# A change to a kernel

A Trainium2 kernel in raw Bass. Each change is traced through the code before it is run; then its result is given, and at the end why.

## The inputs

From the reference program:

~~~python
D_MODEL = 1024
BATCH = 1
SEQ = 512
DEPTH = 2
GRID_W = 64
CTX_LEN = 256
N_HEADS = 8
QK_NOPE = 64
QK_ROPE = 32
V_HEAD = 64
Q_LORA = 384
KV_LORA = 256
W_ATTN_IN = Q_LORA + KV_LORA + QK_ROPE
ATTN_SCALE = 1.0 / math.sqrt(QK_NOPE + QK_ROPE)
Q_BLOCK = 128
ROPE_THETA = 10000.0
FOURIER_GROUPS = 6
FOURIER_GROUP_W = 64
W_FOURIER = FOURIER_GROUPS * FOURIER_GROUP_W
SSM_GROUP_W = 16
SSM_GROUPS = 24
SSM_STATE = 64
W_SSM = SSM_GROUPS * SSM_GROUP_W
W_IN = W_ATTN_IN + W_FOURIER + W_SSM
N_BRANCH = 3
D_FF = 4 * D_MODEL
EPS = 1e-6
kernel_name = "hybrid_mla_fnet_s5_prefix_block"
~~~

The reference program's inputs, by name, type and shape:

~~~text
x: float32 [1, 512, 1024]
c: float32 [1, 1024]
ctx: float32 [1, 256, 1024]
c_ctx: float32 [1024]
ada_w: float32 [2, 1024, 6144]
ada_b: float32 [2, 6144]
ln1: float32 [2, 1024]
ln2: float32 [2, 1024]
w_in: float32 [2, 1024, 1440]
q_norm: float32 [2, 384]
w_uq: float32 [2, 384, 768]
kv_norm: float32 [2, 256]
w_ukv: float32 [2, 256, 1024]
ssm_a_re: float32 [2, 2, 24, 64]
ssm_a_im: float32 [2, 2, 24, 64]
ssm_log_step: float32 [2, 2, 24]
ssm_b_re: float32 [2, 2, 24, 64, 16]
ssm_b_im: float32 [2, 2, 24, 64, 16]
ssm_c_re: float32 [2, 2, 24, 16, 64]
ssm_c_im: float32 [2, 2, 24, 16, 64]
ssm_d: float32 [2, 384]
w_glu: float32 [2, 384, 384]
b_glu: float32 [2, 384]
w_br_attn: float32 [2, 512, 1024]
w_br_fourier: float32 [2, 384, 1024]
w_br_ssm: float32 [2, 384, 1024]
w_gate: float32 [2, 1024, 3072]
b_gate: float32 [2, 3072]
w_out: float32 [2, 1024, 1024]
w_mlp1: float32 [2, 1024, 4096]
w_mlp2: float32 [2, 4096, 1024]
final_norm: float32 [1024]
~~~

## The kernel

This version passes the check below. Parts that the changes do not touch are left out, as marked.

~~~python
from contextlib import ExitStack
import numpy as np
import concourse.bass as bass
from concourse import mybir
F32 = mybir.dt.float32
F32R = mybir.dt.float32r
ALU = mybir.AluOpType
ACT = mybir.ActivationFunctionType
AXX = mybir.AxisListType.X
P = 128
D = 1024
KD = D // P
LAT, CTX = 512, 256
TOK = LAT + CTX
DEPTH = 2
# ... lines 16 to 18 left out
KQ, KKV = QL // P, KVL // P
SCALE = 1.0 / float(np.sqrt(NOPE + ROPE))
GROUPS, GP, NS = 24, 16, 64
# ... lines 22 to 31 left out
N_IN, N_GATES, N_BRANCH, N_OUT, QUARTERS = 12, 24, 10, 8, 4
N_PAIRS = 4
GATES, BRANCHES = N_IN, N_IN + N_GATES + N_PAIRS
OUTS = BRANCHES + N_BRANCH
MLP = OUTS + N_OUT
N_TILES = MLP + QUARTERS * 16
ENDS = (2, 5, 9)
TURN = (0, 3, 1, 2)
def slots(l):
    before, between = 16, 5
# ... lines 42 to 45 left out
RAW_SLOTS, W_SLOTS = 2, 4
ADA_TILES = 48
# ... lines 48 to 51 left out
ADA_SPREAD = {(0, 2): (2, 7), (1, 1): (2, 7), (1, 2): (2, 5)}
# ... lines 53 to 55 left out
SG = GROUPS // S5_PARTS
# ... lines 57 to 66 left out
def ada_tile(row, k):
    return (k // 4) * 8 + 4 * row + k % 4 if row < 2 else row * KD + k
# ... lines 69 to 71 left out
        self.sem, self.book, self.new = sem, book, {}
        self.n, self.body, self.first = 0, None, 0
    def mark(self, key, by=1):
        self.n += by
        self.new[key] = (self.n, self.body)
        return by
    def at(self, key, turn=0):
        n, body = self.book.get(key, (1, None))
        if body is not None:
            n = turn * self.book["loop", body] + n
        return n
    def start_loop(self, name):
        self.body, self.first = name, self.n
# ... lines 85 to 89 left out
def build(nc, A, out, book):
    ctx = ExitStack()
    with ctx:
        BASE = 1152
        EXTRA, CONST = BASE, BASE + 15744
        RING = CONST + 8640
        HREG = RING + (RAW_SLOTS + 2 * W_SLOTS) * KD * P * 4
        REST = HREG + 2 * KD * TOK * 4
        def at(name, off, shape, dt=F32):
            return nc.alloc_sbuf_tensor_at(name, shape, dt, offset=off)
# ... lines 100 to 116 left out
        ident = part(4)
        ones = const("ones", [P, P])
        rope = const("rope", [P, TOK])
        ada = const("ada", [P, DEPTH, ADA_TILES, 2])
        gain = const("gain", [P, DEPTH, 2, KD, 2])
        fnorm = const("fnorm", [P, KD])
# ... lines 123 to 127 left out
        eps_col = const("eps_col", [P, 1])
# ... lines 129 to 134 left out
        whi = at("whi", RING + RAW_SLOTS * 4096, [P, W_SLOTS, KD * P], F32R)
        wlo = at("wlo", RING + (RAW_SLOTS + W_SLOTS) * 4096, [P, W_SLOTS, KD * P], F32R)
        hh = at("hh", HREG, [P, KD, TOK], F32R)
        hl = at("hl", HREG + KD * TOK * 4, [P, KD, TOK], F32R)
        def rest(name, off, shape, dt=F32):
            return at(name, REST + off, shape, dt)
# ... lines 141 to 160 left out
        dft_l = rest("dft_l", 89088, [P, LAT // P, 2, HL])
# ... lines 162 to 186 left out
        sqt = rest("sqt", 73728, [P, 2, TOK])
        sqa = rest("sqa", 79872, [P, TOK])
        root = rest("root", 6144, [P, TOK // 64])
        diag = rest("diag", 12288, [P, TOK])
        sq_s = rest("sq_s", 49152, [P, 2, TOK])
        rs_s = rest("rs_s", 15360, [P, TOK])
        rs_q = rest("rs_q", 110592, [P, TOK])
        midh = rest("midh", 0, [P, KD, TOK], F32R)
        midl = rest("midl", 24576, [P, KD, TOK], F32R)
        mr = rest("mr", 73728, [P, 2, TOK])
        ms = rest("ms", 79872, [P, 2, TOK])
        xo = rest("xo", 73728, [P, KD, LAT])
        class Tables:
            pass
        s5 = [Tables(), Tables()]
        L0, L1 = s5
        L0.abuf = rest("abuf0", 26496, [P, 24, GROUPS])
        L0.pw8 = rest("pw8_0", 28800, [P, CH + 1, 2, GROUPS])
        L0.p_in = rest("p_in0", 84992, [P, CH, 2, GROUPS])
# ... lines 206 to 209 left out
        L0.bin = [rest(f"bin0{j}", o, [P, 2, SG, CH, GP]) for j, o in enumerate((67584, 71680, 39936, 44032))]
        L0.t_in = [rest("t_in00", 82944, [P, SG * CH * GP]), at("t_in01", EXTRA + 4096, [P, SG * CH * GP])]
        L0.cz = [rest(f"cz0{j}", o, [P, 2, SG, CH + 2, GP]) for j, o in enumerate((75776, 55296, 60416))]
# ... lines 213 to 230 left out
        ada_first = [at(f"ada_first{j}", o, [P, D]) for j, o in enumerate(first_at)]
        ada_mixer = [at(f"ada_mixer{j}", o, [P, D]) for j, o in enumerate(
            [EXTRA + 4096 * j for j in range(3)])]
        ada_gap = [at(f"ada_gap{j}", o, [P, D]) for j, o in enumerate(
            [HREG + 6144 + 4096 * j for j in range(4)] + [HREG + 30720 + 4096 * j for j in range(4)]
            + [REST + 86016 + 4096 * j for j in range(6)] + [EXTRA, EXTRA + 4096])]
        ada_mlp = [at(f"ada_mlp{j}", EXTRA + 4096 * j, [P, D]) for j in range(2)]
# ... lines 238 to 241 left out
        ps = ctx.enter_context(nc.psum_tensor("ps", [P, 4, 1024], F32))
        def dram(name, shape):
            return nc.dram_tensor(name, shape, F32, kind="Internal").ap()
        bin_d = dram("bin_d", (P, GROUPS * 2 * P))
        cout_d = dram("cout_d", (DEPTH, P, GROUPS * 2 * P))
        toep_d = dram("toep_d", (DEPTH, P, GROUPS, P))
        zs_d = dram("zs_d", (DEPTH, 3, P, TOK))
# ... lines 249 to 252 left out
        def signal(name):
            signals.append(Signal(ctx.enter_context(nc.semaphore(name)), book.setdefault(name, {})))
            signals[-1].name = name
            return signals[-1]
# ... lines 257 to 265 left out
        w_used = signal("w_used")
# ... lines 267 to 280 left out
        sq_ready = signal("sq_ready")
        sq_used = signal("sq_used")
        sq_summed = signal("sq_summed")
        rms_ready = signal("rms_ready")
        rstd_ready = signal("rstd_ready")
        diag_ready = signal("diag_ready")
        rstd_spread = signal("rstd_spread")
# ... lines 288 to 345 left out
        os_lo = signal("os_lo")
        g_ready = signal("g_ready")
        g_stored = [signal(f"g_stored{u}") for u in range(3)]
        gl_in = [signal(f"gl_in{u}") for u in range(2)]
# ... lines 350 to 355 stand in the diff
        relu_ready = signal("relu_ready")
        midh_ready = signal("midh_ready")
        msq_ready = signal("msq_ready")
        midl_ready = signal("midl_ready")
        fin_ready = signal("fin_ready")
        out_stored = signal("out_stored")
# ... lines 362 to 365 left out
        def product(pe, p, w, kts, xh, xl, n, first, last):
            ins = None
            for i, (kw, kx) in enumerate(kts):
                for j, (ww, xx) in enumerate(((whi, xh), (whi, xl), (wlo, xh))):
                    for a, b in spans(n):
                        ins = pe.matmul(ps[:, p % 4, a:b], ww[:, w % W_SLOTS, kw * P:(kw + 1) * P],
                                        xx[:, kx, a:b], start=(first and i == 0 and j == 0),
                                        stop=(last and i == len(kts) - 1 and j == 2))
            return ins
        def high_step(pe, p, w, k, n):
            for ww in (whi, wlo):
                for a, b in spans(n):
                    pe.matmul(ps[:, p, a:b], ww[:, w % W_SLOTS, k * P:(k + 1) * P], hh[:, k, a:b],
                              start=(k == 0 and ww is whi), stop=False)
        def low_step(pe, p, w, k, n):
            for a, b in spans(n):
                ins = pe.matmul(ps[:, p, a:b], whi[:, w % W_SLOTS, k * P:(k + 1) * P], hl[:, k, a:b],
# ... lines 383 to 390 left out
        def pt_slot(l, h2, g):
            return ((TOK if l == 0 else LAT) // 256 * h2 + g + 1) % 2
        def wait_w(pe, t):
            pe.wait_ge(w_split.sem, 2 * (t + 1))
        def norm_pair(key):
            return 1 if key == (DEPTH, 1) else 3
        def pe_sums(pe, key, n, between=()):
            p = norm_pair(key)
            pe.wait_ge(sq_used.sem, sq_used.at((key, KD - 2)))
            for b in range(n // P):
                pe.matmul(ps[:, p, 2 * b:2 * b + 2], sqa[:, b * P:b * P + P], ones[:, 0:2],
                          start=(b == 0), stop=False, skip_group_check=True)
            for u in between:
                pe_ada(pe, u)
            pe.wait_ge(sq_ready.sem, sq_ready.at((key, KD - 1)))
            for b in range(n // P):
                ins = pe.matmul(ps[:, p, 2 * b:2 * b + 2], sqt[:, (KD - 1) % 2, b * P:b * P + P], ones[:, 0:2],
                                start=False, stop=True, skip_group_check=True)
            ins.then_inc(sq_summed.sem, sq_summed.mark(key))
        def pe_norm(pe, key, n):
            steps = [8 * i + u for i in ADA_GAPS.get(key, ()) for u in range(8)]
            first, second = ADA_SPREAD.get(key, (0, 0))
            pe_sums(pe, key, n, steps[:first])
            for u in steps[first:second]:
                pe_ada(pe, u)
            pe_spread(pe, key, n)
            for u in steps[second:]:
                pe_ada(pe, u)
        def pe_spread(pe, key, n):
            pe.wait_ge(diag_ready.sem, diag_ready.at(key))
            for a, b in spans(n):
                ins = pe.matmul(ps[:, norm_pair(key), a:b], ones[:, :], diag[:, a:b], start=True, stop=True)
            ins.then_inc(rstd_spread.sem, rstd_spread.mark(key))
        pick = ident[:, :].rearrange("p (j s) -> p j s", s=32)[:, :, 0:2]
# ... lines 425 to 440 left out
        def ada_slot(s):
# ... lines 442 to 447 left out
            s %= 8
            if i in ADA_MLP:
                return ada_mlp[s % 2], s % 2
            for blocks in ADA_GAPS.values():
# ... lines 452 to 457 stand in the diff
            w, slot = ada_slot(s)
            pe.wait_ge(ada_full[slot].sem, ada_full[slot].at(s | 1 if s < 8 * ADA_FIRST else s))
            for j in range(4):
                ins = pe.matmul(sums[32 * j:32 * j + 32], svec[:, u, :], w[:, 256 * j:256 * j + 256],
                                start=(u == 0), stop=(u == 7))
            ins.then_inc(ada_used.sem, ada_used.mark(s))
        def pe_turn(pe, i):
# ... lines 465 to 467 left out
            for q in range(2):
                ins = pe.matmul(o[:, q], rows[:, q * P:(q + 1) * P], pick, start=True, stop=True, skip_group_check=True)
# ... lines 470 to 476 left out
        def dve_ada(dve, i):
# ... lines 478 to 480 left out
            dve.tensor_tensor(ada[:, l, 8 * b:8 * b + 8, :].rearrange("p (j q) c -> p q j c", q=2), o,
                              ada_b[:, l, 8 * b:8 * b + 8].rearrange("p (j q) -> p q j", q=2).unsqueeze(3).to_broadcast(
                                  [P, 2, 4, 2]), ALU.add).then_inc(ada_ready.sem, ada_ready.mark(i))
            dve.wait_ge(ada_ready.sem, ada_ready.at(i))
        def dve_gain(dve, l, w, k0, k1):
            r0 = ada_tile((1, 4)[w], k0)
            dve.scalar_tensor_tensor(gain[:, l, w, k0:k1], ada[:, l, r0:r0 + k1 - k0, :], 1.0,
                                     ln[:, l, w, k0:k1].unsqueeze(2).to_broadcast([P, k1 - k0, 2]),
                                     ALU.add, ALU.mult).then_inc(ada_ready.sem, ada_ready.mark(("gain", l, w, k0)))
            dve.wait_ge(ada_ready.sem, ada_ready.at(("gain", l, w, k0)))
# ... lines 491 to 494 left out
        def pe_half(pe, l, h):
# ... lines 496 to 499 left out
            elif h >= 2:
# ... lines 501 to 569 left out
        def sines(act, l):
# ... lines 571 to 573 left out
            act.activation(abuf[:, 9, :], abuf[:, 7, :], ACT.Sin, scale=0.5).then_inc(
                prep_act.sem, prep_act.mark((l, "sin")))
        def pe_layer(pe, l):
# ... lines 577 to 579 left out
            def tile(i, p):
                wait_w(pe, t0 + i)
                product(pe, p, t0 + i, full, hh, hl, TOK if i < 6 else n, True, True).then_inc(
                    w_used.sem, w_used.mark(t0 + i))
            def first_tiles(tiles, k):
# ... lines 585 to 588 left out
                for i in tiles:
                    ins = low_step(pe, i, t0 + i, k, TOK)
                    if k == KD - 1:
                        ins.then_inc(w_used.sem, w_used.mark(t0 + i))
# ... lines 593 to 745 left out
            def project_q(h2, j, kts=range(KQ), p=None):
# ... lines 747 to 752 left out
                if kts[-1] == KQ - 1:
                    if j:
                        ins.then_inc(w_used.sem, w_used.mark(t0 + pair_tile(h2)))
# ... lines 756 to 816 left out
            def branch(seq):
# ... lines 818 to 828 left out
                first = ENDS[j] + 1 - len(xs)
                for i, (xh, xl, k) in enumerate(xs):
# ... lines 831 to 835 left out
                    if b % 8 == 7:
                        ins.then_inc(w_used.sem, w_used.mark(t))
# ... lines 838 to 922 left out
            for k in range(KD):
                pe.wait_ge(msplit_l.sem, msplit_l.at((l, k)))
                for m in range(3):
                    ins = product_step(pe, m, w + m, k, mh, ml, n)
                    if k == KD - 1:
                        ins.then_inc(w_used.sem, w_used.mark(w + m))
            for m in range(3, N_OUT):
                wait_w(pe, w + m)
                pe.wait_ge(x_add.sem, x_add.at((l, m - 3)))
                product(pe, m % 3, w + m, full, mh, ml, n, True, True).then_inc(w_used.sem, w_used.mark(w + m))
            pe_norm(pe, (l, 2), n)
            pe.wait_ge(x_add.sem, x_add.at((l, KD - 1)))
            base = t0 + MLP
            early = mlp_first(l)
            for t in range(QUARTERS * 16):
# ... lines 938 to 943 left out
                if t >= pairs:
# ... lines 945 to 947 left out
                    else:
                        pe.wait_ge(x_add.sem, x_add.at((l, "mlp", pq_, pm - KD)))
                wait_w(pe, base + t)
                if t == early - 1:
                    for k in range(KD):
                        pe.wait_ge(hi_ready.sem, hi_ready.at((l, 2, k)))
                        for i in range(early):
                            high_step(pe, i, base + i, k, n)
                        pe.wait_ge(lo_ready.sem, lo_ready.at((l, 2, k)))
                        for i in range(early):
                            ins = low_step(pe, i, base + i, k, n)
                            if k == KD - 1:
                                ins.then_inc(w_used.sem, w_used.mark(base + i))
                    if l:
                        pe_turn(pe, ADA_GAPS[1, 2][0])
                elif t >= early and m < KD:
                    product(pe, t % pairs, base + t, full, hh, hl, n, True, True).then_inc(
                        w_used.sem, w_used.mark(base + t))
                elif m == KD:
                    for k in range(KD):
# ... lines 968 to 973 stand in the diff
                if l == 0:
                    step = t - MLP_ADA
                    if 0 <= step <= MLP_STEPS and step % 8 == 0:
                        for i in ADA_MLP[step // 8 - 1:step // 8] if step else ADA_GAPS[0, 2]:
# ... lines 978 to 983 left out
                    if t == MLP_OUT:
                        pe.wait_ge(prep_act.sem, prep_act.at((1, "bin", 2 * S5_PARTS - 1)))
                    if MLP_OUT <= t < MLP_OUT + 2 * S5_PARTS and (t - MLP_OUT) % 2 == 0:
                        pe_kernels(pe, 1, (t - MLP_OUT) // 2)
# ... lines 988 to 994 stand in the diff
            pe.wait_ge(ones_ready.sem, ones_ready.at(1))
            pe.wait_ge(silu_ready.sem, silu_ready.at(0))
            for s in range(4):
                pe_ada(pe, s)
# ... lines 999 to 1005 left out
            for l in range(DEPTH):
                pe_layer(pe, l)
        w_main = A["w_main"]
        n_all = DEPTH * N_TILES
        @block.sync
        def _(sp):
# ... lines 1012 to 1029 left out
            for t in range(2, n_all):
# ... lines 1031 to 1033 left out
                late = t - (MLP + MLP_OUT + 6)
# ... lines 1035 to 1037 left out
                if t == BRANCHES + RAW_SLOTS - 1:
                    for u in range(3):
                        sp.wait_ge(g_stored[u].sem, g_stored[u].at((0, N_GATES - 3 + u)))
                    sp.wait_ge(w_used.sem, w_used.at(gate_tile(N_GATES - 1)))
# ... lines 1042 to 1046 left out
                if ahead in (OUTS, N_TILES - 8, N_TILES + OUTS):
                    key = (1, 1) if ahead == N_TILES - 8 else (ahead // N_TILES, 2)
                    if key == (1, 1):
                        sp.wait_ge(w_used.sem, w_used.at(N_TILES - 9))
# ... lines 1051 to 1067 left out
        def _(pool):
            def split(t0, u, i):
                pool.wait_ge(raw_full[u % 2].sem, i * 32 + 16 * (u // 2 + 1))
                if t0:
                    pool.wait_ge(w_used.sem, i * 4 + (u - 3))
                pool.sem_inc(w_turn.sem, 1)
                pool.tensor_scalar(whi[:, u, :], raw[:, u % 2, :], 1.0, 0.0, ALU.mult, ALU.add).then_inc(
                    w_split.sem, 1)
                pool.wait_ge(w_split.sem, i * 8 + (2 * u + 1))
                pool.tensor_tensor(wlo[:, u, :], raw[:, u % 2, :], whi[:, u, :].bitcast(F32), ALU.subtract).then_inc(
# ... lines 1078 to 1083 left out
        def act_square(act, key, n, k):
            l, w = key
            if w == 2:
                act.wait_ge(x_add.sem, x_add.at((l, k)))
            elif l:
                act.wait_ge(x_add.sem, x_add.at((l - 1, "mlp", QUARTERS - 1, k)))
            elif k % 2 == 0:
                act.wait_ge(x_part[k // 2].sem, x_part[k // 2].at(0))
            if k >= 2:
                act.wait_ge(sq_used.sem, sq_used.at((key, max(k - 2, 1))))
            act.activation(sqt[:, k % 2, 0:n], x[:, k, 0:n], ACT.Square).then_inc(
                sq_ready.sem, sq_ready.mark((key, k)))
        def act_squares(act, key, n):
            for k in range(KD):
                act_square(act, key, n, k)
        def act_root(act, key, n):
            act.wait_ge(sq_summed.sem, sq_summed.at(key))
            act.activation(root[:, 0:n // 64], ps[:, norm_pair(key), 0:n // 64], ACT.Sqrt, bias=eps_col[:, 0:1],
                           scale=1.0 / D).then_inc(rms_ready.sem, rms_ready.mark(key))
# ... lines 1103 to 1121 left out
        def act_layer(act, l):
# ... lines 1123 to 1145 left out
            def evacuate(i, dst, p):
                act.wait_ge(w_used.sem, w_used.at(l * N_TILES + i))
                m = TOK if i < 6 else n
                act.copy(dst[:, 0:m], pair(p, m)).then_inc(in_act.sem, in_act.mark((l, i)))
            def square(q, src, k, m):
                if k >= 2:
                    act.wait_ge(sn_used.sem, sn_used.at((l, q, k - 2)))
                act.activation(sq_s[:, k % 2, 0:m], src[:, k, 0:m], ACT.Square).then_inc(
# ... lines 1154 to 1166 left out
            def key_root():
                act.wait_ge(sn_used.sem, sn_used.at((l, 1, KKV - 1)))
                act.activation(rs_s[:, :], ps[:, 0, 0:TOK], ACT.Sqrt, bias=eps_col[:, 0:1],
                               scale=1.0 / (KKV * P)).then_inc(sn_root.sem, sn_root.mark((l, 1)))
            def shared_key():
                act.wait_ge(w_used.sem, w_used.at(l * N_TILES + 5))
# ... lines 1173 to 1182 left out
            def load_transforms():
                for dst, src in ((dft_l, "dft_l"), (dft_c, "dft_c"), (c64, "c64")):
                    act.dma_start(dst[:], A[src]).then_inc(dft_in.sem, dft_in.mark(l, 16))
# ... lines 1186 to 1243 left out
            def gate(k, p):
                m, j = divmod(k, 3)
                act.wait_ge(w_used.sem, w_used.at(l * N_TILES + gate_tile(k)))
# ... lines 1247 to 1249 left out
                act.activation(gt[:, k % 3, 0:n], pair(p, n), ACT.Tanh, bias=b_gate[:, l, b * KD + m:b * KD + m + 1],
                               scale=0.5).then_inc(g_ready.sem, g_ready.mark((l, k)))
# ... lines 1252 to 1263 left out
            act.activation(rs_q[:, 0:n], ps[:, 2, 0:n], ACT.Sqrt, bias=eps_col[:, 0:1], scale=1.0 / (KQ * P)).then_inc(
# ... lines 1265 to 1324 left out
            def copy_query(h2, j, p):
                if j:
                    act.wait_ge(w_used.sem, w_used.at(l * N_TILES + pair_tile(h2)))
# ... lines 1328 to 1332 left out
            for s, (what, k) in enumerate(order):
# ... lines 1334 to 1353 left out
                elif what == "glu":
# ... lines 1355 to 1357 left out
                    act.activation(yp[:, k, 0:n], ps[:, p, 0:n], ACT.Sigmoid, bias=b_glu[:, l, k:k + 1]).then_inc(
                        glu_sig.sem, glu_sig.mark((l, k)))
                    if k == 2:
                        for q, hi, src, kts, m in ((1, zkvh, zkv, KKV, TOK), (0, zqh, zq, KQ, n)):
                            act.wait_ge(sn_scale.sem, sn_scale.at((l, q)))
                            for i in range(kts):
                                act.copy(hi[:, i, 0:m], src[:, i, 0:m]).then_inc(z_hi.sem, z_hi.mark((l, q, i)))
# ... lines 1365 to 1377 left out
            for h2 in range(4):
# ... lines 1379 to 1387 left out
                def exponent(u):
# ... lines 1389 to 1392 left out
                    act.activation(pr[:, u % 3, a:TOK], ps[:, u % 2, a:TOK], ACT.Exp,
                                                      bias=nmx[:, u % 4:u % 4 + 1], scale=SCALE,
# ... lines 1395 to 1399 left out
                for u, (j, b) in enumerate(units):
                    if u + 1 < len(units):
                        exponent(u + 1)
                    if h2 == 1 and u < 6:
                        hi, src = ((osh, osm), (ofh, of))[u // 3]
                        if u == 3:
                            act.wait_ge(fr_evac.sem, fr_evac.at((l, 2)))
                        act.copy(hi[:, u % 3, 0:n], src[:, u % 3, 0:n]).then_inc(os_hi.sem, os_hi.mark((l, u)))
# ... lines 1408 to 1413 left out
                    k0 = 0 if b < 4 else 4
                    act.copy(pts[pt_slot(l, h2, g)][:, j, k0:6, q0:q0 + P],
                                              ps[:, 2, k0 * P:TOK].rearrange("p (k q) -> p k q", q=P)).then_inc(
# ... lines 1417 to 1439 left out
            base = l * N_TILES + MLP
            for t in range(QUARTERS * 16):
                q, m = divmod(t, 16)
                if m < KD:
                    act.wait_ge(w_used.sem, w_used.at(base + t))
# ... lines 1445 to 1449 left out
                    act.activation(midh[:, m, 0:n], mr[:, m % 2, 0:n], ACT.Square).then_inc(
# ... lines 1451 to 1465 left out
            act.wait_ge(msq_ready.sem, msq_ready.at((l, QUARTERS - 1, KD - 1)))
            act.wait_ge(midh_ready.sem, midh_ready.at((l, QUARTERS - 1, KD - 1)))
# ... lines 1468 to 1473 left out
        def _(act):
# ... lines 1475 to 1477 left out
            act.activation(sm[:, 0:1], eps_col[:, 0:1], ACT.Silu).then_inc(silu_ready.sem, silu_ready.mark("table"))
# ... lines 1479 to 1481 left out
            act_square(act, (0, 1), TOK, 0)
            act_square(act, (0, 1), TOK, 1)
            magnitudes(act, 0)
            act_square(act, (0, 1), TOK, 2)
            act_square(act, (0, 1), TOK, 3)
            sines(act, 0)
            act_square(act, (0, 1), TOK, 4)
            act_square(act, (0, 1), TOK, 5)
            act_square(act, (0, 1), TOK, 6)
            act_square(act, (0, 1), TOK, 7)
            act_root(act, (0, 1), TOK)
# ... lines 1493 to 1504 stand in the diff
                dve.wait_ge(sq_used.sem, sq_used.at((key, k - 1)))
            if k:
                dve.tensor_tensor(sqa[:, 0:n], sqt[:, 0, 0:n] if k == 1 else sqa[:, 0:n], sqt[:, k % 2, 0:n],
                                  ALU.add).then_inc(sq_used.sem, sq_used.mark((key, k)))
        def invert(dve, key, n):
            dve.wait_ge(rms_ready.sem, rms_ready.at(key))
            dve.reciprocal(root[:, 0:n // 64], root[:, 0:n // 64]).then_inc(rstd_ready.sem, rstd_ready.mark(key))
            dve.wait_ge(rstd_ready.sem, rstd_ready.at(key))
            shape = [P, n // P, P]
            dve.tensor_tensor(diag[:, 0:n].rearrange("p (b t) -> p b t", t=P), ident[:, :].unsqueeze(1).to_broadcast(shape),
                              root[:, 0:n // 64:2].unsqueeze(2).to_broadcast(shape), ALU.mult).then_inc(
                                  diag_ready.sem, diag_ready.mark(key))
        def dve_norm(dve, l, w, n, first=0, last=KD):
            def lo(k):
                dve.wait_ge(hi_ready.sem, hi_ready.at((l, w, k)))
                at_ = ada_tile(0 if w == 1 else 3, k)
                for s, (a, b) in enumerate(spans(n)):
                    ins = dve.scalar_tensor_tensor(hl[:, k, a:b], nt[:, k % 2, a:b], ada[:, l, at_, s:s + 1],
                                                   hh[:, k, a:b].bitcast(F32), ALU.add, ALU.subtract)
                ins.then_inc(lo_ready.sem, lo_ready.mark((l, w, k)))
            dve.wait_ge(rstd_spread.sem, rstd_spread.at((l, w)))
            for k in range(first, last):
                if k >= 2:
                    dve.wait_ge(lo_ready.sem, lo_ready.at((l, w, k - 2)))
                for s, (a, b) in enumerate(spans(n)):
                    ins = dve.scalar_tensor_tensor(nt[:, k % 2, a:b], x[:, k, a:b], gain[:, l, w - 1, k, s:s + 1],
                                                   ps[:, norm_pair((l, w)), a:b], ALU.mult, ALU.mult)
                ins.then_inc(nt_ready.sem, nt_ready.mark((l, w, k)))
                if k > first:
                    lo(k - 1)
            lo(last - 1)
        def rotate(dve, src, dst, part, n, key):
            dve.tensor_tensor(part[64:96, 0:n], src[64:96, 0:n], rope[64:96, 0:n], ALU.mult).then_inc(
                ropes.sem, ropes.mark((*key, 0)))
            dve.tensor_tensor(dst[0][64:96, 0:n], src[96:128, 0:n], rope[96:128, 0:n], ALU.mult).then_inc(
                ropes.sem, ropes.mark((*key, 1)))
            dve.wait_ge(ropes.sem, ropes.at((*key, 1)))
            dve.tensor_tensor(dst[0][64:96, 0:n], dst[0][64:96, 0:n], part[64:96, 0:n], ALU.add).then_inc(
# ... lines 1543 to 1546 left out
        def dve_layer(dve, l):
            n, ncl = (TOK, NC) if l == 0 else (LAT, NCL)
            order = slots(l)
            def inputs(i):
                dve.wait_ge(w_used.sem, w_used.at(l * N_TILES + i))
# ... lines 1552 to 1583 left out
            def scale(q, src, rs, kts, m):
                dve.wait_ge(sn_root.sem, sn_root.at((l, q)))
                dve.reciprocal(rs[:, 0:m], rs[:, 0:m]).then_inc(rstd_ready.sem, rstd_ready.mark((l, "s", q)))
                dve.wait_ge(rstd_ready.sem, rstd_ready.at((l, "s", q)))
# ... lines 1588 to 1607 left out
            def steps_apart(first, last):
                for c in range(first, last):
# ... lines 1610 to 1613 left out
                    dve.tensor_tensor(ss[:, c + 1], ss[:, c + 1], turned[:, 0], ALU.add).then_inc(
                        scan.sem, scan.mark((l, c, "sum")))
                    dve.wait_ge(scan.sem, scan.at((l, c, "sum")))
                    dve.tensor_tensor(ss[:, c + 1], ss[:, c + 1], turned[:, 1, ::-1, :], ALU.add).then_inc(
                        scan.sem, scan.mark((l, c)))
            def steps(first, last):
# ... lines 1620 to 1622 left out
                for c in range(first, last):
# ... lines 1624 to 1627 left out
                    dve.tensor_tensor(terms[:, 0], terms[:, 0], terms[:, 1, ::-1, :], ALU.add).then_inc(
                        scan.sem, scan.mark((l, c, "sum")))
                    dve.wait_ge(scan.sem, scan.at((l, c, "sum")))
                    dve.tensor_tensor(ss[:, c + 1], ss[:, c + 1], terms[:, 0], ALU.add).then_inc(
# ... lines 1632 to 1680 left out
            for i in range(3):
                dve.wait_ge(y_in[i].sem, y_in[i].at(l))
                y = yp[:, i, 0:n].rearrange("p (s c) -> p s c", s=CH)
                dve.scalar_tensor_tensor(y, zs[:, i, :, 0:ncl], ssm_d[:, l, i:i + 1], y, ALU.mult, ALU.add).then_inc(
# ... lines 1685 to 1701 left out
            for h2 in range(4):
                for j in range(2):
                    if j:
                        dve.wait_ge(w_used.sem, w_used.at(l * N_TILES + pair_tile(h2)))
# ... lines 1706 to 1724 left out
                for u, (j, b) in enumerate(units):
                    dve.wait_ge(exp_ready.sem, exp_ready.at((l, h2, u)))
                    c = u % 4
                    dve.reciprocal(rsm[:, c:c + 1], sm[:, c:c + 1]).then_inc(
# ... lines 1729 to 1735 left out
                    if h2 == 2 and u < 6:
                        hi, lo, src = ((osh, osl, osm), (ofh, ofl, of))[u // 3]
# ... lines 1738 to 1751 left out
            def branch_ready(m, j):
                b = 10 * m + ENDS[j]
                if b % 8 == 7:
                    dve.wait_ge(w_used.sem, w_used.at(l * N_TILES + BRANCHES + b // 8))
                else:
                    dve.wait_ge(br_done.sem, br_done.at((l, m, j)))
            for m in range(KD):
                dve.wait_ge(gl_in[m % 2].sem, gl_in[m % 2].at((l, m)))
                for j in range(3):
# ... lines 1761 to 1765 left out
                    dve.scalar_tensor_tensor((acc, tmp, tmp)[j][:, 0:n], gl[m % 2][:, j, 0:n], 1.0,
                                             pair(3 * m + j, n), ALU.add, ALU.mult).then_inc(
                                                 br_dve.sem, br_dve.mark((l, m, j)))
                    if j == 1:
                        dve.wait_ge(br_dve.sem, br_dve.at((l, m, 1)))
                        dve.tensor_tensor(acc[:, 0:n], acc[:, 0:n], tmp[:, 0:n], ALU.add).then_inc(
# ... lines 1772 to 1774 left out
                    if j == 2:
                        dve.wait_ge(br_dve.sem, br_dve.at((l, m, 2)))
                        dve.tensor_tensor(mf[:, m % 2, 0:n], acc[:, 0:n], tmp[:, 0:n], ALU.add).then_inc(
                            m_ready.sem, m_ready.mark((l, m)))
            split_low(KD - 1)
            def residual(m, p, row):
                for s, (a, b) in enumerate(spans(n)):
                    ins = dve.scalar_tensor_tensor(x[:, m, a:b], pair(p, n)[:, a:b],
                                                   ada[:, l, ada_tile(row, m), s:s + 1],
                                                   x[:, m, a:b], ALU.mult, ALU.add)
                return ins
            dve.wait_ge(x_in.sem, x_in.at(("out", l)))
            for m in range(KD):
                if m == KD - 1:
                    add_squares(dve, (l, 2), m - 1, n)
                dve.wait_ge(w_used.sem, w_used.at(l * N_TILES + OUTS + m))
                residual(m, m % 3, 2).then_inc(x_add.sem, x_add.mark((l, m)))
                if 0 < m < KD - 1:
                    add_squares(dve, (l, 2), m - 1, n)
            invert(dve, (l, 2), n)
# ... lines 1795 to 1798 left out
            base = l * N_TILES + MLP
            for t in range(QUARTERS * 16):
                q, m = divmod(t, 16)
                if m < KD:
# ... lines 1803 to 1807 left out
                    dve.wait_ge(msq_ready.sem, msq_ready.at((l, q, m)))
                    dve.wait_ge(midh_ready.sem, midh_ready.at((l, q, m)))
                    dve.tensor_tensor(midl[:, m, 0:n], ms[:, m % 2, 0:n], midh[:, m, 0:n].bitcast(F32),
                                      ALU.subtract).then_inc(midl_ready.sem, midl_ready.mark((l, q, m)))
                else:
# ... lines 1813 to 1818 stand in the diff
                        add_squares(dve, (l + 1, 1), m - 1, n)
                if l == 0:
                    if KD <= t < KD + 5:
                        (coefficients, powers, inverses, input_weights, table_rows)[t - KD](dve, 1)
# ... lines 1823 to 1828 left out
                            output_tables(dve, 1, c)
                    if t == MLP_ADA + MLP_STEPS + 2:
                        for i in (*ADA_GAPS[0, 2], *ADA_MLP):
                            dve_ada(dve, i)
# ... lines 1833 to 1839 stand in the diff
        steps_done = [0]
        def tt(dve, o, a, b, op, key=None):
            steps_done[0] += 1
            do(dve, dve.tensor_tensor(o, a, b, op), key or ("step", steps_done[0]))
# ... lines 1844 to 1850 left out
        def cmul(dve, o_re, o_im, xr, xi, yr, yi, ta, tb, negate=False, key=None):
# ... lines 1852 to 1858 left out
            else:
                tt(dve, o_im, ta, tb, ALU.add, key)
        def coefficients(dve, l):
# ... lines 1862 to 1873 left out
            ts(dve, t, th, float(1 / two_pi), big, ALU.mult, ALU.add)
            ts(dve, t, t, big, None, ALU.subtract)
            stt(dve, r, t, -c1, th, ALU.mult, ALU.add)
            stt(dve, r, t, -c2, r, ALU.mult, ALU.add)
            stt(dve, r, t, -c3, r, ALU.mult, ALU.add)
# ... lines 1879 to 1895 left out
        def doubled(dve, l, by):
            pw8, (t1, t2) = s5[l].pw8, s5[l].t_in
            src, dst, f = pw8[:, 1:1 + by], pw8[:, 1 + by:1 + 2 * by], pw8[:, by]
# ... lines 1899 to 1940 left out
        def wide(dve, mat, pows, g0, n_, o, t, negate, key):
            shape = [P, SG, n_, GP]
            xr, xi = (mat[:, c, g0:g0 + SG].unsqueeze(2).to_broadcast(shape) for c in range(2))
            yr, yi = (pows[:, 0:n_, c, g0:g0 + SG].rearrange("p s g -> p g s").unsqueeze(3).to_broadcast(shape)
# ... lines 1945 to 1964 left out
        def _(dve):
            dve.memset(svec[:], 0.0).then_inc(ones_ready.sem, ones_ready.mark("svec"))
            dve.memset(ones[:], 1.0).then_inc(ones_ready.sem, ones_ready.mark(0))
            dve.memset(eps_col[:], EPS).then_inc(ones_ready.sem, ones_ready.mark(1))
# ... lines 1969 to 1973 left out
            doubled(dve, 0, 1)
            invert(dve, (0, 1), TOK)
            doubled(dve, 0, 2)
            dve_ada(dve, 0)
# ... lines 1978 to 1989 stand in the diff
    f = np.ascontiguousarray
    a = {k: np.asarray(v) for k, v in inp.items()}
    L = DEPTH
    rows = np.concatenate([a["x"][0], a["ctx"][0]], 0)
    t = {"x_t": f(rows.T.reshape(KD, P, TOK).transpose(1, 0, 2))}
    def tiles(w):
        k, m = w.shape
        return w.reshape(k // P, P, m // P, P).transpose(2, 1, 0, 3).reshape(m // P, P, k)
    def cols(v):
        return np.moveaxis(v.reshape(*v.shape[:-1], -1, P), -1, 0)
    order = np.argsort([ada_tile(r, k) for r in range(6) for k in range(KD)])
    aw = a["ada_w"].reshape(L, KD, P, ADA_TILES, P)[:, :, :, order].reshape(L, KD, P, ADA_BLOCKS, D)
    t["ada_w"] = f(aw.transpose(0, 3, 1, 2, 4).reshape(L * ADA_TILES, P, D))
    t["fnorm"] = f(cols(a["final_norm"]))
# ... lines 2004 to 2009 left out
    for l in range(L):
# ... lines 2011 to 2030 left out
        main.append(br.reshape(P, N_BRANCH, D).transpose(1, 0, 2))
        main.append(tiles(a["w_out"][l]))
        w1, w2 = tiles(a["w_mlp1"][l]), tiles(a["w_mlp2"][l])
        for q in range(QUARTERS):
            main.append(w1[q * KD:(q + 1) * KD])
            main.append(w2[:, :, q * D:(q + 1) * D])
# ... lines 2037 to 2053 left out
        np.eye(P, dtype=np.float32))], 1))
# ... lines 2055 to 2087 left out
~~~

## The check

Each version is built for the chip and then run in the instruction-level simulator with its race detector on. The run must end, and the outputs must be finite and agree with the reference within bounds. A version can fail by a data race, a semaphore race, a deadlock, NaN or inf, wrong values, a read of memory that it has not written, or a refusal by the build. The simulator fills memory that was never written with NaN and refuses most reads of bytes that still belong to an earlier tile.

## Change 1, to the kernel above

~~~diff
--- before.py
+++ after.py
@@ -350,6 +350,7 @@
         br_done = signal("br_done")
         br_dve = signal("br_dve")
         m_ready = signal("m_ready")
+        last_half = signal("last_half")
         msplit_h = signal("msplit_h")
         msplit_l = signal("msplit_l")
         x_add = signal("x_add")
@@ -452,6 +453,37 @@
                 if i in blocks:
                     s += 8 * blocks.index(i)
             return ada_gap[s], s
+        END, TAIL = (DEPTH, 1), LAT // 2
+        def pe_last(pe, w, kts, h):
+            for k in kts:
+                for j, (ww, xx) in enumerate(((whi, midh), (whi, midl), (wlo, midh))):
+                    ins = pe.matmul(ps[:, 3, 512 * h:512 * h + TAIL], ww[:, w % W_SLOTS, k * P:(k + 1) * P],
+                                    xx[:, k, TAIL * h:TAIL * h + TAIL], start=(k == 0 and j == 0),
+                                    stop=(k == KD - 1 and j == 2))
+            return ins
+        def pe_tail_sums(pe, h, src, first):
+            for b in range(TAIL // P):
+                c = TAIL * h + b * P
+                ins = pe.matmul(ps[:, 1, 512 * h + 2 * b:512 * h + 2 * b + 2], src[:, c:c + P], ones[:, 0:2],
+                                start=(first and b == 0), stop=not first, skip_group_check=True)
+            return ins
+        def pe_tail_spread(pe, h):
+            pe.wait_ge(diag_ready.sem, diag_ready.at((END, h)))
+            pe.matmul(ps[:, 1, 512 * h:512 * h + TAIL], ones[:, :], diag[:, TAIL * h:TAIL * h + TAIL],
+                      start=True, stop=True).then_inc(rstd_spread.sem, rstd_spread.mark((END, h)))
+        def pe_tail(pe, w):
+            pe_last(pe, w, range(KD), 0).then_inc(last_half.sem, last_half.mark(0))
+            pe_last(pe, w, range(KD // 2), 1)
+            pe.wait_ge(sq_used.sem, sq_used.at((END, KD - 2)))
+            for h in range(2):
+                pe_tail_sums(pe, h, sqa, True)
+            pe.wait_ge(sq_ready.sem, sq_ready.at((END, KD - 1, 0)))
+            pe_tail_sums(pe, 0, sqt[:, (KD - 1) % 2], False).then_inc(sq_summed.sem, sq_summed.mark((END, 0)))
+            pe_last(pe, w, range(KD // 2, KD), 1).then_inc(w_used.sem, w_used.mark(w))
+            pe_tail_spread(pe, 0)
+            pe.wait_ge(sq_ready.sem, sq_ready.at((END, KD - 1, 1)))
+            pe_tail_sums(pe, 1, sqt[:, (KD - 1) % 2], False).then_inc(sq_summed.sem, sq_summed.mark((END, 1)))
+            pe_tail_spread(pe, 1)
         def pe_ada(pe, s):
             i, u = divmod(s, 8)
             sums = ada_home(i)[0]
@@ -968,6 +1000,8 @@
                         pe.wait_ge(midl_ready.sem, midl_ready.at((l, q, k)))
                         ins = product_step(pe, t % pairs, base + t, k, midh, midl, n)
                     ins.then_inc(w_used.sem, w_used.mark(base + t))
+                elif l and t == QUARTERS * 16 - 1:
+                    pe_tail(pe, base + t)
                 elif m > KD:
                     product(pe, t % pairs, base + t, full, midh, midl, n, True, True).then_inc(
                         w_used.sem, w_used.mark(base + t))
@@ -988,7 +1022,7 @@
             if l == 0:
                 pe.wait_ge(ada_ready.sem, ada_ready.at(ADA_MLP[-1]))
                 pe.wait_ge(prep_act.sem, prep_act.at((1, "v", S5_PARTS - 1)))
-            pe_norm(pe, (l + 1, 1), n)
+                pe_norm(pe, (l + 1, 1), n)
         block = ctx.enter_context(nc.Block())
         @block.tensor
         def _(pe):
@@ -1493,12 +1527,21 @@
             act_rows(act, 0)
             for l in range(DEPTH):
                 act_layer(act, l)
-            act_squares(act, (DEPTH, 1), LAT)
-            act_root(act, (DEPTH, 1), LAT)
-            for k in range(KD):
-                act.wait_ge(fin_ready.sem, fin_ready.at(k))
-                act.dma_start(out[:, k, :], xo[:, k, :]).then_inc(out_stored.sem, out_stored.mark(k, 16))
-            act.wait_ge(out_stored.sem, out_stored.at(KD - 1))
+            for k in range(KD - 1):
+                act_square(act, END, LAT, k)
+            for h in range(2):
+                act.wait_ge(last_half.sem, last_half.at(0))
+                act.wait_ge(x_add.sem, x_add.at((1, "mlp", QUARTERS - 1, KD - 1, h)))
+                act.wait_ge(sq_used.sem, sq_used.at((END, KD - 3)))
+                act.activation(sqt[:, (KD - 1) % 2, TAIL * h:TAIL * h + TAIL], x[:, KD - 1, TAIL * h:TAIL * h + TAIL],
+                               ACT.Square).then_inc(sq_ready.sem, sq_ready.mark((END, KD - 1, h)))
+                act.wait_ge(sq_summed.sem, sq_summed.at((END, h)))
+                act.activation(root[:, 4 * h:4 * h + 4], ps[:, 1, 512 * h:512 * h + 4], ACT.Sqrt, bias=eps_col[:, 0:1],
+                               scale=1.0 / D).then_inc(rms_ready.sem, rms_ready.mark((END, h)))
+            for k in range(0, KD, 2):
+                act.wait_ge(fin_ready.sem, fin_ready.at(k + 1))
+                act.dma_start(out[:, k:k + 2, :], xo[:, k:k + 2, :]).then_inc(out_stored.sem, out_stored.mark(k, 16))
+            act.wait_ge(out_stored.sem, out_stored.at(KD - 2))
         def add_squares(dve, key, k, n):
             dve.wait_ge(sq_ready.sem, sq_ready.at((key, k)))
             if k > 1:
@@ -1813,6 +1856,10 @@
                     m -= KD
                     if q == QUARTERS - 1 and m == KD - 1:
                         add_squares(dve, (l + 1, 1), m - 1, n)
+                    if l and t == QUARTERS * 16 - 1:
+                        dve.wait_ge(last_half.sem, last_half.at(0))
+                        residual_half(dve, 0)
+                        continue
                     dve.wait_ge(w_used.sem, w_used.at(base + t))
                     residual(m, t % mlp_pairs(l), 5).then_inc(x_add.sem, x_add.mark((l, "mlp", q, m)))
                     if q == QUARTERS - 1 and 0 < m < KD - 1:
@@ -1833,7 +1880,31 @@
                         for w in range(2):
                             for k in (0, KD // 2):
                                 dve_gain(dve, 1, w, k, k + KD // 2)
-            dve.wait_ge(x_add.sem, x_add.at((l, "mlp", QUARTERS - 1, KD - 1)))
+            if l == 0:
+                dve.wait_ge(x_add.sem, x_add.at((l, "mlp", QUARTERS - 1, KD - 1)))
+        def residual_half(dve, h):
+            a, b = TAIL * h, TAIL * h + TAIL
+            dve.scalar_tensor_tensor(x[:, KD - 1, a:b], ps[:, 3, 512 * h:512 * h + TAIL],
+                                     ada[:, 1, ada_tile(5, KD - 1), 0:1], x[:, KD - 1, a:b], ALU.mult, ALU.add).then_inc(
+                                         x_add.sem, x_add.mark((1, "mlp", QUARTERS - 1, KD - 1, h)))
+        def invert_half(dve, h):
+            dve.wait_ge(rms_ready.sem, rms_ready.at((END, h)))
+            dve.reciprocal(root[:, 4 * h:4 * h + 4], root[:, 4 * h:4 * h + 4]).then_inc(
+                rstd_ready.sem, rstd_ready.mark((END, h)))
+            dve.wait_ge(rstd_ready.sem, rstd_ready.at((END, h)))
+            shape = [P, TAIL // P, P]
+            dve.tensor_tensor(diag[:, TAIL * h:TAIL * h + TAIL].rearrange("p (b t) -> p b t", t=P),
+                              ident[:, :].unsqueeze(1).to_broadcast(shape),
+                              root[:, 4 * h:4 * h + 4:2].unsqueeze(2).to_broadcast(shape), ALU.mult).then_inc(
+                                  diag_ready.sem, diag_ready.mark((END, h)))
+        def finish_half(dve, h, k0, k1):
+            dve.wait_ge(rstd_spread.sem, rstd_spread.at((END, h)))
+            dve.wait_ge(x_add.sem, x_add.at((1, "mlp", QUARTERS - 1, KD - 1, h)))
+            a, b = TAIL * h, TAIL * h + TAIL
+            for k in range(k0, k1):
+                dve.scalar_tensor_tensor(xo[:, k, a:b], x[:, k, a:b], fnorm[:, k:k + 1],
+                                         ps[:, 1, 512 * h:512 * h + TAIL], ALU.mult, ALU.mult).then_inc(
+                                             fin_ready.sem, fin_ready.mark(k if h else ("first", k)))
         def do(dve, ins, key):
             ins.then_inc(prep_dve.sem, prep_dve.mark(key))
             dve.wait_ge(prep_dve.sem, prep_dve.at(key))
@@ -1978,12 +2049,13 @@
             dve_gain(dve, 0, 0, 0, KD // 2)
             for l in range(DEPTH):
                 dve_layer(dve, l)
-            invert(dve, (DEPTH, 1), LAT)
-            dve.wait_ge(rstd_spread.sem, rstd_spread.at((DEPTH, 1)))
-            for k in range(KD):
-                dve.scalar_tensor_tensor(xo[:, k, :], x[:, k, 0:LAT], fnorm[:, k:k + 1],
-                                                            ps[:, norm_pair((DEPTH, 1)), 0:LAT], ALU.mult, ALU.mult).then_inc(
-                                                                fin_ready.sem, fin_ready.mark(k))
+            invert_half(dve, 0)
+            dve.wait_ge(w_used.sem, w_used.at(N_TILES + MLP + QUARTERS * 16 - 1))
+            residual_half(dve, 1)
+            finish_half(dve, 0, 0, KD // 2)
+            invert_half(dve, 1)
+            finish_half(dve, 0, KD // 2, KD)
+            finish_half(dve, 1, 0, KD)
         for s in signals:
             book[s.name] = s.new
 def lay_out(inp):
~~~

### Trace

1. Hunks in order.
 - `last_half`: one new semaphore.
 - `END, TAIL = (DEPTH, 1), LAT // 2`, so TAIL = 256, plus PE helpers `pe_last`, `pe_tail_sums`, `pe_tail_spread`, `pe_tail`. They touch `ps` pairs 3 and 1, `whi`/`wlo`, `midh`/`midl`, `sqa`, `sqt`, `diag`.
 - MLP loop of PE: a new branch at l = 1, t = 63 calls `pe_tail`.
 - `pe_norm(pe, (l + 1, 1), n)` now runs for l = 0 only.
 - ACT end: squares for k 0 to 6, then two halves of k = 7 with a root each; stores of `xo` two rows at a time.
 - DVE MLP loop: at t = 63 of layer 1, wait `last_half`, `residual_half(dve, 0)`, `continue`.
 - DVE layer end: the final `x_add` wait is kept for l = 0; helpers `residual_half`, `invert_half`, `finish_half` are new.
 - DVE end: the halves are interleaved, writing `xo`.

2. Is the new branch reached? At t = 63, m = 15, so `elif t >= early and m < KD` and `elif m == KD` are false, and the new `elif` stands before `elif m > KD`. `wait_w(pe, base + t)` precedes the chain, so weights are ready. That question closes.

3. PSUM banks. `ps` is [P, 4, 1024] F32, 4 KiB a pair, two banks each. Pair 3 columns 0:256 lie in bank 6 and 512:768 in bank 7. Pair 1 gives banks 2 and 3 likewise. Could DVE read a bank while PE writes it? `residual_half(dve, 0)` reads bank 6 after `last_half`, which sits on the last matmul of half 0; PE then writes bank 7. ACT's root of half 0 reads bank 2 after `sq_summed` (END, 0); PE's next write there is `pe_tail_spread(pe, 0)`, which waits `diag_ready` (END, 0), downstream of that root. `finish_half` of half 0 reads bank 2 while PE writes bank 3. No collision appears.

4. Pair 1 may hold an earlier tile's product. `pe_tail` waits `sq_used.at((END, KD - 2))`, an `add_squares` that DVE issues at m = 7 after the residual of m = 6. VectorE is a strict FIFO, and k = 6's square waited on `x_add` for m = 6, so every earlier residual is complete. The pair-1 reuse is covered.

5. Accumulation bits. `pe_tail_sums(pe, h, sqa, True)` starts only at b = 0; b = 1 writes columns 2:4 without start. The Trainium skill's PSUM page says a first matmul clears the bits of its whole 2 KiB bank and a later one overwrites where the bit is clear. The `sqt` pass then adds. The two halves use different banks, so neither clears the other. Sums are correct.

6. Is there a cycle of waits? PE finishes half 0, then half of half 1, waits `sq_used` for 6 (DVE, needing ACT's square 6, needing `x_add` 6), then `sq_ready` (END, 7, 0), which ACT sends after `residual_half(dve, 0)`. PE finishes half 1, marks `w_used`, waits `diag_ready` 0 from `invert_half(dve, 0)`, which needs ACT's root 0. DVE then takes `w_used`, does `residual_half(dve, 1)`, waits `rstd_spread` 0. ACT takes `x_add` for half 1, and so on. Every wait has an earlier source; no deadlock is seen.

7. `sqt` slots. k = 7 uses slot 1; ACT waits `sq_used` for k = 5, the slot's previous reader. k = 6 uses slot 0, read by DVE alone. Within `sqt`, the reuse holds.

8. The aliases now need arithmetic, because `xo` writing has moved ahead of the second half's squares. The lines are `sqt = rest("sqt", 73728, [P, 2, TOK])` and `xo = rest("xo", 73728, [P, KD, LAT])`. A `sqt` slot is 768 × 4 = 3072 bytes; an `xo` row is 512 × 4 = 2048 bytes.
 - `sqt[:, 1, 0:256]` is 76800 to 77824.
 - `sqt[:, 1, 256:512]` is 77824 to 78848.
 - `xo[:, 0, 0:256]` is 73728 to 74752, in slot 0, whose last reader, `add_squares` 6, is done.
 - `xo[:, 1, 0:256]` is 75776 to 76800, the unused end of slot 0.
 - `xo[:, 2, 0:256]` is 77824 to 78848.
 - `xo[:, 3, 0:256]` is 79872 to 80896, which is `sqa[:, 0:256]`.
So `xo` row 2's first half is exactly the second half of the last square.

9. Does anything order them? DVE issues `residual_half(dve, 1)`, then `finish_half(dve, 0, 0, KD // 2)`, which covers k = 0 to 3. Its waits are `rstd_spread.at((END, 0))` and `x_add` of half 0. PE increments the former in `pe_tail_spread(pe, 0)`, issued before `pe.wait_ge(sq_ready.sem, sq_ready.at((END, KD - 1, 1)))` and before `pe_tail_sums(pe, 1, sqt[:, (KD - 1) % 2], False)`. ACT writes `sqt[:, 1, 256:512]` once `x_add` of half 1 arrives, with no wait on `fin_ready`. DVE's wait that would cover PE's read, `rms_ready` (END, 1) in `invert_half(dve, 1)`, comes after the k = 2 write. Thus DVE's write of `xo[:, 2, 0:256]` is unordered against both ACT's write and PE's read of the same 1024 bytes.

10. The `sqa` alias by contrast: PE reads `sqa` for both halves before `pe_tail_spread(pe, 0)`, and matmuls complete in program order, so `rstd_spread` 0 covers `xo` row 3. The second half's `xo` writes come after `rstd_spread` (END, 1), which follows every `sqt` read. Stores wait `fin_ready` of the odd row in half 1, the later half, so both rows are whole.

11. Weighing. Control flow, banks, accumulation and waits hold. The clash in steps 8 and 9 exists on every schedule, since no chain of semaphores joins the accesses; depending on timing it would also spoil the sums or output row 2, but the race detector should name it first. The forecast is a data race on SBUF between `xo[:, 2, 0:256]` and `sqt[:, 1, 256:512]`.

Verdict before the run: it fails with a data race (chance of passing: 4 in 100).

### Result

The version failed with a data race.

~~~text
RaceCondition: Single-core race (core 0)
WRITE(xo_132) without proper synchronization with prior op WRITE(sqt_121) which is Activation instruction #881, but this WRITE is only synchronized with Activation instructions through #880.
Prior Instruction I-15048 : ACT Activation wait:S[sq_used]>=29 out=[dt.float32@sqt_121_set+1024:[[1536, 128], [1, 256]]] in=[dt.float32@x_119_set+5632:[[6144, 128], [1, 256]], 0, 1, 0] func=ActivationFunctionType.Square  update:S[sq_ready]++1
Current Instruction I-18905 : DVE TensorScalarPtr out=[dt.float32@xo_132_set+1024:[[4096, 128], [1, 256]]] in=[dt.float32@x_119_set+1536:[[6144, 128], [1, 256]], dt.float32@fnorm_54_set+2:[[8, 128], [1, 1]], dt.float32@ps_set+1024:[[4096, 128], [1, 256]]] op0=AluOpType.mult reverse0=False op1=AluOpType.mult reverse1=False apply_transpose=False is_tensor_scalar_addr=False is_scalar_tensor_tensor=True is_tensor_tensor_scan=False negate_second_output=False  update:S[fin_ready]++1
~~~

## Trying a fix

Steps 8 and 9 found it: prior write sqt_121+1024 (768 + 256) is ACT #881, the second-half square; current write xo_132+1024 is row 2, synchronized only through #880. Rows from 2 on must follow `invert_half(dve, 1)`, whose `rms_ready` wait follows PE's read.

~~~diff
--- before.py
+++ after.py
@@ -2053,7 +2053,7 @@
             dve.wait_ge(w_used.sem, w_used.at(N_TILES + MLP + QUARTERS * 16 - 1))
             residual_half(dve, 1)
-            finish_half(dve, 0, 0, KD // 2)
+            finish_half(dve, 0, 0, 2)
             invert_half(dve, 1)
-            finish_half(dve, 0, KD // 2, KD)
+            finish_half(dve, 0, 2, KD)
             finish_half(dve, 1, 0, KD)
         for s in signals:
~~~

Rows 0 and 1 of the first half end at byte 76800, where `sqt` slot 1 begins, so they may stay early. Row 2 then waits behind ACT's square, PE's sums and ACT's root. No count changes: every `fin_ready` key is still marked once, and the stores wait on second-half marks. `invert_half(dve, 1)` needs no first-half `xo`, so no cycle arises. The remaining risk is an alias in left-out lines that the first race hid. Chance of passing: 90 in 100.

The patched version passed the check.

The pass confirms that moving the first halves of rows 2 and 3 behind `invert_half(dve, 1)` cures the race in the simulator; the patched version was not run on a chip. "Rows from 2 on must follow" is too wide: among the first-half rows only row 2 shares bytes with that square, and step 10 clears row 3. The patch therefore gives up the early place of row 3 as well as row 2's.

## Why change 1 failed

The rule, in the Trainium skill's overview: engines run in parallel and are ordered only by semaphores, so a write to bytes that another engine still uses needs a wait that covers that use. Before the change DVE wrote `xo` only after one full `rstd_spread`, behind every sum and so behind every read of `sqt`. Without such a wait, a chip is exposed to corrupted sums or output.

The trace in hindsight. Steps 8 and 9 decided it, and they hold: the bytes coincide, and no wait before the early row 2 write covers the last square. The message names the pair of writes; the conflict with PE's read in step 9 it does not name, and the patched version orders that too.

The trace did not compare `diag` and `root` with `midh`, which they also overlap. The order holds there: `diag[:, 0:256]` at 12288 covers `midh[:, 4, 0:256]`, and `root[:, 0:8]` at 6144 covers `midh[:, 2, 0:8]`, both already read before `last_half`. `diag[:, 256:512]` covers `midh[:, 4, 256:512]`, which PE reads in half 1, and `invert_half(dve, 1)` writes it after DVE's wait for that half's `w_used`.

Step 4 holds whatever the left-out `mlp_pairs` returns, since every earlier residual is done. The reuse of pair 3 by `pe_last`, which no step checked, does rest on left-out lines: on `mlp_pairs` and on the wait under `if t >= pairs:`, which is printed only in part. The patched version keeps the PSUM use and the waits of steps 3, 5 and 6 and only moves the `finish_half` instructions of two rows, so its pass supports those steps in the simulator; it settles nothing about a chip.

To carry over. When a change moves a write ahead of work that it used to follow, compare the bytes of that write with every buffer that this work still reads or writes, and check that an order covers each use of a shared byte.
